# hybrid layer with modulated normalisation, two-direction chunked scan, pooling and gated projection

A Trainium2 kernel in Tile, and a series of changes to it. Each change is traced through the code, then its result is given.

The kernel first normalises and modulates the tokens into float16 high and low halves, and then loops over eight values of `j`, where `shifted` runs dense projections on the tensor engine and shifts them with the vector engine. Beside each projection, `beside` advances generators in `side` (`prep_kk`, `prep_v`, `prep_scan`) that prepare scan operands and store them in DRAM scratch. `gate_row` computes one quarter of the output gate row into `sGT`, accumulating in PSUM bank `B1`. Later phases run the chunked scan with pooling and gate work as filler, and then the output projection. Semaphores are generated from the accesses, and tiles of one tag share a fixed number of slots, so a first write that finds them all taken waits until an earlier tile of its tag has had its last access.

## The inputs

The reference program's inputs, by name, type and shape:

~~~text
x: float32 [1, 1024, 2048]
c: float32 [1, 2048]
ctx: float32 [1, 256, 2048]
c_ctx: float32 [2048]
norm_g: float32 [1, 2048]
w_ada: float32 [1, 2048, 6144]
b_ada: float32 [1, 6144]
w_in: float32 [1, 2048, 6400]
shift_mu: float32 [1, 2, 3328]
w0: float32 [1, 2, 1024]
w_up: float32 [1, 2, 64, 1024]
a0: float32 [1, 2, 1024]
a_up: float32 [1, 2, 64, 1024]
k_k: float32 [1, 1024]
k_a: float32 [1, 1024]
r_k: float32 [1, 16, 64]
lnx_g: float32 [1, 1024]
lnx_b: float32 [1, 1024]
w_pool: float32 [1, 4, 256, 256]
pool_scale: float32 [1, 1024]
w_out: float32 [1, 2048, 2048]
final_g: float32 [2048]
~~~

## The kernel

This version passes the check below. Parts that the changes do not touch are left out, as marked.

~~~python
from contextlib import ExitStack
import concourse.bass as bass
import concourse.tile as tile
from concourse import mybir
from concourse._compat import with_exitstack
F32 = mybir.dt.float32
F32R = mybir.dt.float32r
F16 = mybir.dt.float16
AF = mybir.ActivationFunctionType
ALU = mybir.AluOpType
PSUM = bass.MemoryType.PSUM
DRAM = bass.MemoryType.DRAM
D = 2048
NTOK = 1024
NCTX = 256
NALL = NTOK + NCTX
KT = 16
NP = 8
C = 64
NCH = NALL // C
CCH = NCTX // C
CDEC = 0.6065306597126334
HS = 8.0
WS = 64.0
HW = HS * WS
TWS = 64.0
DAS = 16.0
UPS = 16.0
RING = 10
BVS = 2
WRAW = 2
FILL0 = 10
SCT = (1, 3, 5, 7)
INVT = 9
HP_STEP = 800
HP_SIDE = 1000
SIDE0 = 0
HP_OUT = 200
ARB = 2
BKB = 4
SVB = 3
BTB = 2
FB = 2
QS = (1, 1, 1, 0, 0, 0, 0, 0, 0, 0, 0, 1)
WAB = 4
WRING = 5
WINDOWS = (2, 4, 8, 16)
SEGS = ((0, NCTX), (NCTX, NTOK))
PC_NORMG, PC_MU0, PC_MU1, PC_W0, PC_A0, PC_KK, PC_KA, PC_RK, PC_LG, PC_LB, PC_PS, PC_BADA = (
    0, 16, 42, 68, 84, 100, 108, 116, 124, 132, 140, 148)
NPAR = 148 + 48
@with_exitstack
def hybrid_layer_kernel(ctx: ExitStack, tc: tile.TileContext, I, out, dbg=None):
    nc = tc.nc
    mm = nc.tensor.matmul
    V, S, G = nc.vector, nc.scalar, nc.gpsimd
# ... lines 57 to 59 left out
    psum = ctx.enter_context(tc.tile_pool(name="psum", bufs=1, space=PSUM))
    cst = ctx.enter_context(tc.tile_pool(name="cst", bufs=1))
    dram = ctx.enter_context(tc.tile_pool(name="dram", bufs=1, space=DRAM))
    cnt = [0]
    def nm(s):
        cnt[0] += 1
        return f"{s}_{cnt[0]}"
    def bank(tag, bufs=1):
        return psum.tile([128, 512], F32, tag=tag, bufs=bufs, name=nm("ps"))
    def dense_bank():
        return bank("d0")
    sAR = dram.tile([4, NCH, 128, 2, 2, 2, C], F32, name="sAR")
    sBK = dram.tile([4, NCH, 128, 2, 2, 2, C], F32, name="sBK")
    sBV = dram.tile([NP, 128, NTOK], F32, name="sBV")
    sV = dram.tile([4, NCH, 2, C, 2, C], F32, name="sV")
    sG = dram.tile([8, 128, NTOK], F32, name="sG")
    sGT = dram.tile([1, D], F32, name="sGT")
    sM = dram.tile([16, 128, NTOK], F32, name="sM")
    par = cst.tile([128, NPAR], F32, name="par")
    idma(par, I["par"])
    ident = cst.tile([128, 128], F32, name="ident")
    idma(ident, I["ident"])
    cv = cst.tile([128, KT, 2], F32, name="cv")
    idma(cv, I["cvec"])
    eps_rms = cst.tile([128, 1], F32, name="eps_rms")
    V.memset(eps_rms, 1e-6)
    eps_ln = cst.tile([128, 1], F32, name="eps_ln")
    V.memset(eps_ln, 64e-5)
    cneg = cst.tile([128, 1], F32, name="cneg")
    V.memset(cneg, -0.5 * CDEC)
    cpos = cst.tile([128, 1], F32, name="cpos")
    V.memset(cpos, 0.5 * CDEC)
    PCt = cst.tile([128, 4, NCH, 2, 2], F32, name="PCt")
    def make_silu(pool):
        silu = pool.tile([128, KT, 32], F32, name=nm("silu"))
        th0 = pool.tile([128, KT, 2], F32, name=nm("th0"))
        V.memset(silu, 0.0)
        S.activation(th0, cv, AF.Tanh, scale=0.5)
        V.tensor_scalar(th0, th0, 1.0, 0.5, op0=ALU.add, op1=ALU.mult)
        V.tensor_tensor(silu[:, :, 0:2], cv, th0, ALU.mult)
        return silu
    c0s = cst.tile([128, 26], F32, name="c0s")
    V.tensor_tensor(c0s, par[:, PC_MU0:PC_MU0 + 26], par[:, PC_MU1:PC_MU1 + 26], ALU.add)
    V.tensor_scalar(c0s, c0s, -1.0 / HW, 1.0 / HW, op0=ALU.mult, op1=ALU.add)
    hw0 = cst.tile([128, 32], F32, name="hw0")
    V.tensor_scalar(hw0, par[:, PC_W0:PC_W0 + 32], 0.5, None, op0=ALU.mult)
    kah = cst.tile([128, 8], F32, name="kah")
    V.tensor_scalar(kah, par[:, PC_KA:PC_KA + 8], 0.5, None, op0=ALU.mult)
    kab = cst.tile([128, 8], F32, name="kab")
    V.tensor_scalar(kab, par[:, PC_KA:PC_KA + 8], -0.5, 1.0, op0=ALU.mult, op1=ALU.add)
    nrm = cst.tile([128, 16], F32, name="nrm")
    V.tensor_scalar(nrm, par[:, PC_NORMG:PC_NORMG + 16], HS, None, op0=ALU.mult)
    c0e = cst.tile([128, 2], F32, name="c0e")
    V.tensor_scalar(c0e, c0s[:, 24:26], HW, None, op0=ALU.mult)
    gsc = cst.tile([128, 32], F32, name="gsc")
    V.tensor_scalar(gsc, par[:, PC_RK:PC_RK + 32], 0.5 / HW, None, op0=ALU.mult)
    rks, lgs, lbs, pss = gsc[:, 0:8], gsc[:, 8:16], gsc[:, 16:24], gsc[:, 24:32]
    wp = ctx.enter_context(tc.tile_pool(name="wp", bufs=1))
    hlstack = ctx.enter_context(ExitStack())
    hl_pool = hlstack.enter_context(tc.tile_pool(name="hl", bufs=1))
    hhi = [hl_pool.tile([128, NTOK], F16, name=f"hhi{k}") for k in range(KT)]
    hlo = [hl_pool.tile([128, NTOK], F16, name=f"hlo{k}") for k in range(KT)]
    p1stack = ctx.enter_context(ExitStack())
    hc_pool = p1stack.enter_context(tc.tile_pool(name="hc", bufs=1, reuse_waits="tile"))
    chi = [hc_pool.tile([128, NCTX], F16, name=f"chi{k}") for k in range(KT)]
    clo = [hc_pool.tile([128, NCTX], F16, name=f"clo{k}") for k in range(KT)]
    def dense_w(jt, kq):
        return split_w(I["w_in"][jt, :, 4 * kq:4 * kq + 4, :])
    def split_w(src):
        raw = wp.tile([128, 4, 128], F32, tag="wraw", bufs=WRAW, name=nm("wraw"))
        dma(raw, src)
        whi = wp.tile([128, 4, 128], F16, tag="whi", bufs=WRING, name=nm("whi"))
        wlo = wp.tile([128, 4, 128], F16, tag="wlo", bufs=WRING, name=nm("wlo"))
        S.activation(whi, raw, AF.Copy, scale=WS)
        V.scalar_tensor_tensor(wlo, raw, WS, whi, op0=ALU.mult, op1=ALU.subtract)
        return whi, wlo
    def dense_mm(ps, part, kq, w):
        hi, lo, o, n = part
        for k in range(4):
            kt = 4 * kq + k
            mm(ps[:, :n], w[0][:, k, :], hi[kt][:, o:o + n], start=(kt == 0), stop=False)
            mm(ps[:, :n], w[0][:, k, :], lo[kt][:, o:o + n], start=False, stop=False)
            mm(ps[:, :n], w[1][:, k, :], hi[kt][:, o:o + n], start=False, stop=(kt == KT - 1))
    def dense_tile(jt, pss, parts):
        ws = []
        for i, (ps, part) in enumerate(zip(pss, parts)):
            for kq in range(4):
                if not i:
                    ws.append(dense_w(jt, kq))
                dense_mm(ps, part, kq, ws[kq])
                yield i if kq == 3 else None
    LAT = [(hhi, hlo, 0, 512), (hhi, hlo, 512, 512)]
    ALL = LAT + [(chi, clo, 0, 256)]
    heads = hc_pool.tile([128, 288], F32, name="heads")
    idma(heads, I["heads"])
    headr = hc_pool.tile([128, 256], F32R, name="headr")
    S.copy(headr, heads[:, 0:256])
    bones, hexp, hsum = headr[:, 0:128], headr[:, 128:256], heads[:, 256:288]
    sel = hc_pool.tile([128, 130], F32, name="sel")
    idma(sel, I["sel"])
    silu = make_silu(hc_pool)
    def mod_row(kt, wt, ps):
        g = kt % 4
        mm(ps[32 * g:32 * g + 32, :], silu[:, kt, :], wt, start=(kt < 4), stop=(kt >= 12))
    with ExitStack() as p0:
        xp = p0.enter_context(tc.tile_pool(name="xp", bufs=1))
        wap = p0.enter_context(tc.tile_pool(name="wap", bufs=3))
        xs = [xp.tile([128, NALL], F32, name=f"xs{k}") for k in range(KT)]
# ... lines 168 to 170 left out
        ones = xp.tile([128, 128], F32, name="ones")
# ... lines 172 to 183 left out
        modc = xp.tile([128, 32, 2], F32, name="modc")
        shp = xp.tile([128, KT, 2], F32, name="shp")
        rstd = hc_pool.tile([128, NALL + 4], F32, tag="k", bufs=2, name="rstd")
        banks = [[bank(t) for t in ("d0", "d1", "A0")], [bank(t) for t in ("A1", "B0", "DY")]]
        def weights(tiles, q):
            return [dense_w(jt, q) for jt in tiles]
        def quarter(ws, q):
            for k in range(2):
                for ps, part in zip(banks[k], ALL):
                    dense_mm(ps, part, q, ws[k])
        def mod(w, room=None):
            ps = bank(("B1", "XU")[w % 2])
            for kt in range(KT):
                wt = room[kt].bitcast(F32) if room else wap.tile([128, 512], F32, tag="wa", bufs=WAB, name=nm("wa"))
                dma(wt, I["w_ada"][w, kt // 4, :, kt % 4])
                mod_row(kt, wt, ps)
            rows = wp.tile([128, 512], F32, tag="f", bufs=FB, name=nm("rows"))
            S.copy(rows, ps)
            for i in range(4):
                mm(ps[:, 2 * i:2 * i + 2], rows[:, 128 * i:128 * i + 128], sel[:, 0:2], start=True, stop=True)
            V.tensor_tensor(
                modc[:, 4 * w:4 * w + 4, :], ps[:, 0:8].rearrange("p (a b) -> p a b", b=2),
                par[:, PC_BADA + 4 * w:PC_BADA + 4 * w + 4].unsqueeze(2).broadcast_to([128, 4, 2]), ALU.add)
        def segments(q):
            for kt in range(4 * q, 4 * q + 4):
                yield kt, 1, xs[kt][:, 0:NCTX], rstd[:, 0:NCTX], chi[kt], clo[kt]
                yield kt, 0, xs[kt][:, NCTX:NALL], rstd[:, NCTX:NALL], hhi[kt], hlo[kt]
        def scaled(q):
            mc = modc[:, 16 + 4 * q:20 + 4 * q, :]
            V.scalar_tensor_tensor(mc, mc, 1.0, nrm[:, 4 * q:4 * q + 4].unsqueeze(2).broadcast_to([128, 4, 2]),
                                   op0=ALU.add, op1=ALU.mult)
            for kt, which, xv, rv, hi, lo in segments(q):
                V.scalar_tensor_tensor(xv, xv, modc[:, 16 + kt, which:which + 1], rv, op0=ALU.mult, op1=ALU.mult)
                S.copy(hi, xv)
                V.tensor_tensor(lo, xv, hi, ALU.subtract)
        def moved(q):
            V.tensor_scalar(shp[:, 4 * q:4 * q + 4, :], modc[:, 4 * q:4 * q + 4, :], HS, None, op0=ALU.mult)
            for kt, which, xv, rv, hi, lo in segments(q):
                sh = shp[:, kt, which:which + 1]
                S.activation(hi, xv, AF.Identity, bias=sh)
                V.scalar_tensor_tensor(lo, xv, sh, hi, op0=ALU.add, op1=ALU.subtract)
        mod(4, hhi[0:8] + hlo[0:8])
        for i, (o, n) in enumerate(chunks):
            ps = banks[0][i]
            V.tensor_tensor(sqa[0][i][:, :n], sqa[0][i][:, :n], sqa[1][i][:, :n], ALU.add)
            mm(ps[:, :n], ones, sqa[0][i][:, :n], start=True, stop=True)
            S.activation(rstd[:, o:o + n], ps[:, :n], AF.Sqrt, bias=eps_rms, scale=1.0 / D)
            V.reciprocal(rstd[:, o:o + n], rstd[:, o:o + n])
        ws = weights((24, 25), 0)
        scaled(0)
        for q in range(1, 4):
            mod(4 + q)
            quarter(ws, q - 1)
            ws = weights((24, 25), q)
            scaled(q)
        mod(0)
        quarter(ws, 3)
        ws = weights((8, 16), 0)
        moved(0)
        early = []
        for k in range(2):
            u = hc_pool.tile([128, NALL + 4], F32, tag="k", bufs=2, name=nm("ue"))
            for i, (o, n) in enumerate(((258, 512), (770, 512), (1, 256))):
                S.activation(u[:, o:o + n], banks[k][i][:, :n], AF.Copy, scale=1.0 / HW)
            early.append(u)
        banks = [[bank(t) for t in ("d0", "d1", "A0")], [bank(t) for t in ("A1", "B0", "DY")]]
        for q in range(1, 4):
            mod(q)
            quarter(ws, q - 1)
            ws = weights((8, 16), q)
            moved(q)
        eb = hc_pool.tile([128, 2, 2], F32, name="eb")
        for k in range(2):
            ps = bank(("B1", "XU")[k])
            for kq in range(4):
                wt = wap.tile([128, 512], F32, tag="wa", bufs=WAB, name=nm("we"))
                dma(wt.rearrange("p (k c) -> p k c", k=4), I["w_in"][24 + k, :, 4 * kq:4 * kq + 4, :])
                for g in range(4):
                    mm(ps[:, 0:2], wt[:, 128 * g:128 * g + 128], shp[:, 4 * kq + g, :],
                       start=(kq + g == 0), stop=(kq + g == 6))
            V.tensor_scalar(eb[:, k, :], ps[:, 0:2], 1.0 / HS, None, op0=ALU.mult)
        quarter(ws, 3)
    p1 = p1stack.enter_context(tc.tile_pool(name="p1", bufs=1, reuse_waits="tile"))
    def shift(jt, u, s, so=0, with_ctx=True):
        for uo, (sp, n) in ((1, SEGS[0]), (258, SEGS[1])):
            if sp == 0 and not with_ctx:
                continue
            sv = s[:, so + sp:so + sp + n]
            V.scalar_tensor_tensor(sv, u[:, uo - 1:uo - 1 + n], par[:, PC_MU0 + jt:PC_MU0 + jt + 1], sv,
                                   op0=ALU.mult, op1=ALU.add)
            V.scalar_tensor_tensor(sv, u[:, uo + 1:uo + 1 + n], par[:, PC_MU1 + jt:PC_MU1 + jt + 1], sv,
                                   op0=ALU.mult, op1=ALU.add)
    def edges(u):
        for i in (0, 257, 1282):
            G.memset(u[:, i:i + 1], 0.0)
    def shifted(jt, s, with_ctx=True, pss=None, tags=("d0", "d1", "A0")):
        u = p1.tile([128, NALL + 4], F32, tag="u", name=nm("u"))
        edges(u)
        parts = ALL if with_ctx else LAT
        gen = range(3)
        if pss is None:
            pss = [bank(t) for t in tags[:len(parts)]]
            gen = dense_tile(jt, pss, parts)
        so = 0 if with_ctx else -NCTX
        places = ((258, NCTX), (770, NCTX + 512), (1, 0))
        for i in gen:
            if i is not None:
                n = parts[i][3]
                uo, sp = places[i]
                S.activation(u[:, uo:uo + n], pss[i][:, :n], AF.Copy, scale=1.0 / HW)
                S.activation(s[:, so + sp:so + sp + n], pss[i][:, :n], AF.Copy, scale=c0s[:, jt:jt + 1])
            yield
        shift(jt, u, s, so, with_ctx)
        yield
    def run(gen):
        for _ in gen:
            pass
    lora = [[p1.tile([128, NALL], F16, name=f"lora{k}{d}") for d in range(2)] for k in range(2)]
    for k in range(2):
        s, u = p1.tile([128, NALL], F32, tag="A", name=nm("s")), early[k]
        edges(u)
        for w, (uo, (sp, n)) in enumerate(((258, SEGS[1]), (1, SEGS[0]))):
            S.activation(u[:, uo:uo + n], u[:, uo:uo + n], AF.Identity, bias=eb[:, k, w:w + 1])
            S.activation(s[:, sp:sp + n], u[:, uo:uo + n], AF.Copy, scale=c0e[:, k:k + 1])
        shift(24 + k, u, s)
        if k == 0:
            S.activation(s, s, AF.Tanh)
        sc = TWS if k == 0 else DAS
        hi = p1.tile([128, NALL], F16, tag="th", name=nm("lhi"))
        lo = p1.tile([128, NALL], F16, tag="vt", name=nm("llo"))
        S.activation(hi, s, AF.Copy, scale=sc)
        V.scalar_tensor_tensor(lo, s, sc, hi, op0=ALU.mult, op1=ALU.subtract)
        for d in range(2):
            dma(lora[k][d][0:64, :], hi[64 * d:64 * d + 64, :])
            dma(lora[k][d][64:128, :], lo[64 * d:64 * d + 64, :])
    d1 = p1.tile([128, 5, 65], F32, name="d1")
    V.memset(d1, 0.0)
    V.memset(d1[:, :, 0:1], 1.0)
    def rev(ap):
        return ap[:, ::-1]
    def ch(ap):
        return ap.rearrange("p (c t) -> p c t", t=C)
    def lora_weights(j):
        ur = p1.tile([128, 4, 128], F32, tag="bv", name=nm("ur"))
        for k in range(2):
            for d in range(2):
                for h in range(2):
                    dma(ur[64 * h:64 * h + 64, 2 * k + d, :], I["w_up" if k == 0 else "a_up"][d][:, 128 * j:128 * j + 128])
        uhi = p1.tile([128, 4, 128], F16, tag="uhi", name=nm("uhi"))
        ulo = p1.tile([128, 4, 128], F16, tag="ulo", name=nm("ulo"))
        S.activation(uhi, ur, AF.Copy, scale=UPS)
        V.scalar_tensor_tensor(ulo, ur, UPS, uhi, op0=ALU.mult, op1=ALU.subtract)
        return uhi, ulo
    def prep_kk(j, kx, c):
        tmp = p1.tile([128, NALL], F32, tag="A", name=nm("sqk"))
        S.activation(tmp, kx, AF.Square, scale=par[:, PC_KK + j:PC_KK + j + 1])
        psn = bank("A1")
        for g in range(4):
            mm(psn[32 * g:32 * g + 32, 0:320], hsum, tmp[:, 320 * g:320 * g + 320], start=True, stop=True)
        yield
        rn = p1.tile([128, 320], F32, tag="rn", name=nm("rn"))
        rnh = p1.tile([128, 320], F32R, tag="rnh", name=nm("rnh"))
        rnl = p1.tile([128, 320], F32R, tag="rnl", name=nm("rnl"))
        S.activation(rn, psn[:, 0:320], AF.Sqrt, scale=4.0)
        V.tensor_scalar(rn, rn, 2e-12, None, op0=ALU.max)
        V.reciprocal(rn, rn)
        S.copy(rnh, rn)
        V.tensor_tensor(rnl, rn, rnh.bitcast(F32), ALU.subtract)
        yield
        kkh = c["kkh"] = p1.tile([128, NALL], F32, tag="kkh", name=nm("kkh"))
        for g in range(4):
            psr = bank("A1" if g % 2 else "B0")
            gs = slice(32 * g, 32 * g + 32)
            mm(psr[:, 0:320], hexp[gs, :], rnh[gs, :], start=True, stop=False)
            mm(psr[:, 0:320], hexp[gs, :], rnl[gs, :], start=False, stop=True)
            sl = slice(320 * g, 320 * g + 320)
            V.scalar_tensor_tensor(kkh[:, sl], kx[:, sl], par[:, PC_KK + j:PC_KK + j + 1], psr[:, 0:320],
                                   op0=ALU.mult, op1=ALU.mult)
        yield
    def prep_v(j, vx):
        Q, p = j // 2, j % 2
        vt = p1.tile([128, 10, 2, C], F32, tag="vt", name=nm("vt"))
        for i0, n in ((0, 4), (4, 4), (8, 2)):
            psr = bank("B0")
            for i in range(i0, i0 + n):
                nc.tensor.transpose(psr[:, 128 * (i - i0):128 * (i - i0) + 128], vx[:, 128 * i:128 * i + 128], ident)
            S.copy(vt[:, i0:i0 + n].rearrange("p i h c -> p (i h c)"), psr[:, :128 * n])
            yield
        for half in range(2):
            for h in range(2):
                Q7(sV[Q, half::2, h, :, p, :].rearrange("c t v -> t c v"), vt[64 * half:64 * half + 64, :, h, :])
        yield
    def prep_scan(j, kx, vx, rx, c):
# ... lines 377 to 380 left out
        for d in range(2):
            def order(ap, o, n):
                return rev(ap[:, o:o + n]) if d else ap[:, o:o + n]
            outs = []
            for k in range(2):
                th = p1.tile([128, NALL], F32, tag="th" if k == 0 else f"ta{d}", name=nm("th"))
                for o, n, base in ((0, 256, 0), (256, 512, 256), (768, 512, 256)):
                    psz = bank("XU" if k == 0 else "DY")
                    mm(psz[:, :n], uhi[:, 2 * k + d, :], lora[k][d][:, o:o + n], start=True, stop=False)
                    mm(psz[:, :n], ulo[:, 2 * k + d, :], lora[k][d][:, o:o + n], start=False, stop=True)
                    if d == 0:
                        dst = th[:, o:o + n]
# ... lines 393 to 395 left out
                    S.activation(dst, psz[:, :n], AF.Tanh, bias=hw0[:, 16 * k + 8 * d + j:16 * k + 8 * d + j + 1],
                                 scale=0.5 / (UPS * (TWS if k == 0 else DAS)))
                outs.append(th)
                yield
            th, ta = outs
            W = p1.tile([128, NCH, 65], F32, tag="W", name=nm("W"))
            IW = p1.tile([128, NCH, 65], F32, tag="IW", name=nm("IW"))
            G.memset(W[:, :, 0:1], 0.0)
            G.memset(IW[:, :, 0:1], 0.0)
            S.activation(W[:, :, 1:65], ch(th), AF.Exp, bias=cneg, scale=-0.5 * CDEC)
            S.activation(IW[:, :, 1:65], ch(th), AF.Exp, bias=cpos, scale=0.5 * CDEC)
            for t in (W, IW):
                for i in range(4):
# ... lines 409 to 412 left out
            BK = p1.tile([128, NCH, 2, C], F32, tag="BK", name=nm("BK"))
            tb = p1.tile([128, NALL], F32, tag="A", name=nm("tb"))
            for o, n in SEGS:
                V.scalar_tensor_tensor(tb[:, o:o + n], ta[:, o:o + n], 1.0, order(kkh, o, n), op0=ALU.add, op1=ALU.mult)
            V.tensor_tensor(BK[:, :, 0, :], ch(tb), IW[:, :, 1:65], ALU.mult)
            S.activation(ta, ta, AF.Identity, bias=kab[:, j:j + 1], scale=kah[:, j:j + 1])
            for o, n in SEGS:
                V.tensor_tensor(ta[:, o:o + n], ta[:, o:o + n], order(kx, o, n), ALU.mult)
# ... lines 421 to 425 left out
            A = p1.tile([128, NALL], F32, tag="A", name=nm("A"))
# ... lines 427 to 430 left out
            R = p1.tile([128, NTOK], F32, tag="R", name=nm("R"))
# ... lines 432 to 434 left out
            Q8(sAR[Q, CCH:NCH, :, 1, p, d].rearrange("c q t -> q c t"), ch(R))
            kds.append(ta)
            yield
        kd = p1.tile([128, NTOK], F32, tag="R", name=nm("kds"))
        V.tensor_tensor(kd, kds[0][:, NCTX:NALL], rev(kds[1][:, NCTX:NALL]), ALU.add)
        V.scalar_tensor_tensor(kd, kd, rks[:, j:j + 1], rx, op0=ALU.mult, op1=ALU.mult)
        kdh = p1.tile([128, NTOK], F32R, tag="kkh", name=nm("kdh"))
        kdl = p1.tile([128, NTOK], F32R, tag="A", name=nm("kdl"))
        S.copy(kdh, kd)
        V.tensor_tensor(kdl, kd, kdh.bitcast(F32), ALU.subtract)
        yield
        bv = p1.tile([128, NTOK], F32, tag="bv", name=nm("bv"))
        for i in range(2):
            psb = bank(("B1", "A1")[i])
            mm(psb, bones, kdh[:, 512 * i:512 * i + 512], start=True, stop=False)
            mm(psb, bones, kdl[:, 512 * i:512 * i + 512], start=False, stop=True)
            V.tensor_tensor(bv[:, 512 * i:512 * i + 512], psb, vx[:, NCTX + 512 * i:NCTX + 512 * i + 512], ALU.mult)
        Q9(sBV[j], bv)
        yield
    silu2 = hc_pool.tile([128, KT, 32], F16, name="silu2")
    V.memset(silu2, 0.0)
    S.activation(silu2[:, :, 0], silu[:, :, 0], AF.Copy, scale=HS)
    V.scalar_tensor_tensor(silu2[:, :, 1], silu[:, :, 0], HS, silu2[:, :, 0], op0=ALU.mult, op1=ALU.subtract)
    def gate_row(q):
        ps = bank("B1")
        for kt in range(KT):
            ws = split_w(I["w_ada"][8 + q, kt // 4, :, kt % 4].rearrange("p (a b) -> p a b", a=4))
            g = kt % 4
            for n in range(2):
                mm(ps[32 * g:32 * g + 32, :], silu2[:, kt, :], ws[n].rearrange("p a b -> p (a b)"),
                   start=(kt < 4 and n == 0), stop=(kt >= 12 and n == 1))
        rows = wp.tile([128, 512], F32, tag="f", bufs=FB, name=nm("rows"))
        S.copy(rows, ps)
        ps = bank("B1")
        mm(ps[0:32, :], sel[:, 2:34], rows, start=True, stop=True)
        gt = wp.tile([1, 512], F32, tag="f", bufs=FB, name=nm("gt"))
        bg = wp.tile([1, 512], F32, tag="f", bufs=FB, name=nm("bg"))
        dma(bg, I["b_gt"][0:1, 512 * q:512 * q + 512])
        V.scalar_tensor_tensor(gt, ps[0:1, :], 1.0 / HW, bg, op0=ALU.mult, op1=ALU.add)
        dma(sGT[0:1, 512 * q:512 * q + 512], gt)
    side = []
    def advance():
        while side:
            if next(side[0], side) is not side:
                return
            side.pop(0)
    def beside(gen):
        for n, _ in enumerate(gen):
            if n >= SIDE0:
                advance()
    def drain():
        while side:
            advance()
    for j in range(NP):
        held = {}
        pre = banks if j == 0 else (None, None)
        kx = hc_pool.tile([128, NALL + 4], F32, tag="k", bufs=2, name=nm("k"))[:, 0:NALL]
        beside(shifted(8 + j, kx, pss=pre[0]))
        drain()
        vx = p1.tile([128, NALL], F32, tag="v", name=nm("v"))
        side.append(prep_kk(j, kx, held))
        beside(shifted(16 + j, vx, pss=pre[1]))
        side.append(prep_v(j, vx))
        rx = p1.tile([128, NTOK], F32, tag="r", name=nm("r"))
        beside(shifted(j, rx, with_ctx=False, tags=("XU", "B1") if j == 0 else ("d0", "d1")))
        side.append(prep_scan(j, kx, vx, rx, held))
        if j < 4:
            gate_row(j)
    drain()
    p1stack.close()
    with ExitStack() as p2s:
        p2 = p2s.enter_context(tc.tile_pool(name="p2", bufs=1, reuse_waits="tile"))
        mask = p2.tile([128, 2, 2, 128], F32, name="mask")
        idma(mask, I["mask"])
        rc = p2.tile([128, 4, C], F32, name="rc")
        idma(rc, I["rc"])
        up = p2.tile([128, 8, 80], F32, name="up")
        G.memset(up, 0.0)
        def lat_tile(jt):
            pss = [bank("d0"), bank("d1")]
            for i in dense_tile(jt, pss, LAT):
                if i is None:
                    yield None
                else:
                    yield i, pss[i]
        def silu_gate(ps):
            sg = wp.tile([128, 512], F32, tag="f", bufs=FB, name=nm("sg"))
            S.activation(sg, ps, AF.Tanh, scale=0.5 / HW)
            V.scalar_tensor_tensor(sg, sg, 1.0, ps, op0=ALU.add, op1=ALU.mult)
            return sg
        def gate_tile(idx, jt):
            for x in lat_tile(jt):
                if x is None:
                    yield
                    continue
                i, ps = x
                Q3(sG[idx, :, 512 * i:512 * i + 512], silu_gate(ps))
                yield
        def pool_tile(jj, z):
            g = jj // 2
            win = WINDOWS[g]
            for x in lat_tile(34 + jj):
# ... lines 537 to 539 left out
                i, ps = x
                S.activation(up[:, :, 8:72], ps.rearrange("p (r t) -> p r t", t=C), AF.Copy, scale=1.0 / HW)
                a = p2.tile([128, 8, 80], F32, tag="pa", name=nm("pa"))
                V.tensor_tensor(a[:, :, 1:80], up[:, :, 0:79], up[:, :, 1:80], ALU.add)
                lo, hi, half = 1, 79, 1
                while 2 * half < win:
                    b = p2.tile([128, 8, 80], F32, tag="pb" if half != 2 else "pa", name=nm("pb"))
# ... lines 547 to 550 left out
                V.tensor_tensor(zv, a[:, :, 8:72], rc[:, g].unsqueeze(1).broadcast_to([128, 8, C]), ALU.mult)
                V.tensor_tensor(zv, zv, up[:, :, 8:72], ALU.subtract)
                yield
        def pool_group(g):
            zs = [p2.tile([128, NTOK], F32, tag=f"z{k}", name=nm("z")) for k in range(2)]
            for k in range(2):
                yield from pool_tile(2 * g + k, zs[k])
            for m in range(2):
                wpool = p2.tile([128, 2, 128], F32, tag="wpool", name=nm("wpool"))
                dma(wpool, I["w_pool"][:, g, :, 128 * m:128 * m + 128])
                for x in lat_tile(42 + 2 * g + m):
                    if x is None:
# ... lines 563 to 566 left out
                    for k in range(2):
                        mm(ps, wpool[:, k, :], zs[k][:, 512 * i:512 * i + 512], start=(k == 0), stop=(k == 1))
                    V.scalar_tensor_tensor(sg, ps, pss[:, 2 * g + m:2 * g + m + 1], sg, op0=ALU.mult, op1=ALU.mult)
                    Q2(sM[8 + 2 * g + m, :, 512 * i:512 * i + 512], sg)
                    yield
        def filler():
            def gates(*ms):
                for m in ms:
                    yield from gate_tile(m, 26 + m)
                    gates_done[0] += 1
            for g in range(4):
                yield from gates(2 * g, 2 * g + 1)
                yield from pool_group(g)
        gates_done = [0]
        NFILL = 24 * 10
        st8 = {}
        hss = [slice(64 * h, 64 * h + 64) for h in range(2)]
        def get(Q, g):
            if (Q, g) not in st8:
                st8[(Q, g)] = dict(SUV=[], NA=[], MR=[], BKt=[])
            return st8[(Q, g)]
        def scores(Q, g, s):
# ... lines 589 to 591 left out
            AR = p2.tile([128, ns, 2, 2, C], F32, tag="AR", bufs=ARB, name=nm("AR"))
            BK = p2.tile([128, 2, 2, 128], F32, tag="BK", bufs=BKB, name=nm("BK"))
            dma(BK.rearrange("q p d x -> q (p d x)"), sBK[Q, c].rearrange("q p d s t -> q (p d s t)"))
            dma(AR.rearrange("q a p d t -> q (a p d t)"), sAR[Q, c, :, 0:ns].rearrange("q a p d t -> q (a p d t)"))
            NA = p2.tile([128, 2, 2, 2, C], F32, tag="NA", bufs=RING, name=nm("NA"))
            MR = None
            if g:
                MR = p2.tile([128, 2, 2, 2, C], F32, tag="MR", bufs=RING, name=nm("MR"))
            b["NA"].append(NA)
            b["MR"].append(MR)
            ps = [bank(f"A{h}") for h in range(2)]
            for p in range(2):
                for d in range(2):
                    u = 2 * p + d
                    for h in range(2):
                        hs = hss[h]
                        mm(ps[h][:, 64 * ns * u:64 * ns * (u + 1)], BK[hs, p, d, :], AR[hs, :, p, d, :], start=True, stop=True)
            for h in range(2):
                pv = ps[h][:, 0:256 * ns].rearrange("q (p d a t) -> q p d a t", p=2, d=2, a=ns)
                V.tensor_tensor(NA[:, h], pv[:, :, :, 0, :],
                                mask[:, h, :, 0:64].unsqueeze(1).broadcast_to([128, 2, 2, C]), ALU.mult)
            if s == 0:
                b["dn"] = dram.tile([2, 2, 4, 4, 32, 32], F32, tag="dn", bufs=3, name=nm("dn"))
# ... lines 615 to 624 left out
        def inverse(Q, g):
            b = get(Q, g)
            c0 = CCH * g
            NA = b["NA"]
            TTf = p2.tile([128, 32, 32], F32, tag="TT", bufs=2, name=nm("TT"))
            TT = TTf[0:64]
            idma(TT.rearrange("q a b -> q (a b)"), b["dn"].rearrange("k h c u s t -> (k h c u) (s t)"))
            T = p2.tile([128, 16, C], F32, tag="T", bufs=2, name=nm("T"))
# ... lines 633 to 635 left out
            for s in range(30, 0, -1):
                n = 31 - s
                tm = p2.tile([64, s, n], F32, tag="tm", name=nm("tm"))
# ... lines 639 to 646 left out
            dt = dram.tile([2, 2, 16, 32, 32], F32, tag="dt", bufs=2, name=nm("dt"))
            dtt = dram.tile([2, 16, 32, 32], F32, tag="dtt", bufs=2, name=nm("dtt"))
            idma(dtt.rearrange("h u s t -> (h u) (s t)"), T1c.rearrange("q a b -> q (a b)"))
            idma(dt.rearrange("k h u s t -> (k h u) (s t)"), TT.rearrange("q a b -> q (a b)"))
            T1 = p2.tile([128, 16, 32], F32, tag="T1", name=nm("T1"))
# ... lines 652 to 657 left out
            yield
            ps = bank("B0")
            for u in range(16):
                for h in range(2):
                    s, p, d = u // 4, (u // 2) % 2, u % 2
                    mm(ps[64 * h + 32:64 * h + 64, 32 * u:32 * u + 32], NA[s][64 * h:64 * h + 32, h, p, d, 32:64],
                       T1[64 * h:64 * h + 32, u, :], start=True, stop=True)
            Rp = p2.tile([128, 16, 32], F32, tag="T1", name=nm("Rp"))
# ... lines 666 to 668 left out
            yield
            ps = bank("B1")
            for u in range(16):
                for h in range(2):
                    r0 = 64 * h + 32
                    mm(ps[64 * h:64 * h + 32, 32 * u:32 * u + 32], Rp[r0:r0 + 32, u, :], T[r0:r0 + 32, u, 32:64],
                       start=True, stop=True)
            for h in range(2):
                S.copy(T[64 * h:64 * h + 32, :, 32:64], ps[64 * h:64 * h + 32, :].rearrange("q (u t) -> q u t", t=32))
            yield
        def load_step(Q, g, s):
            b = get(Q, g)
            SUV = p2.tile([128, 2, 2, 2, C], F32, tag="SUV", bufs=SVB, name=nm("SUV"))
            c = CCH * g + s
            for h in range(2):
                for d in range(2):
                    cn = c if d == 0 else CCH - 1 - c if c < CCH else NCH - 1 + CCH - c
                    QV[d](SUV[hss[1 - h], h, :, d, :], sV[Q, cn, h])
            b["SUV"].append(SUV)
            for h in range(2):
                dma(b["NA"][s][hss[h], h].rearrange("q p d t -> q (p d) t"),
                    sAR[Q, c, hss[h], 0].rearrange("q p d t -> q (p d) t"))
            if c < NCH - 1:
                BK = p2.tile([128, 2, 2, 128], F32, tag="BK", bufs=BKB, name=nm("BK"))
                dma(BK.rearrange("q p d x -> q (p d x)"), sBK[Q, c].rearrange("q p d s t -> q (p d s t)"))
                BKt = p2.tile([128, 2, 2, 2, C], F32, tag="BKt", bufs=BTB, name=nm("BKt"))
                pst = bank(f"B{c % 2}")
                for u in range(4):
                    nc.tensor.transpose(pst[:, 128 * u:128 * u + 128], BK[:, u // 2, u % 2, :], ident)
                S.copy(BKt.rearrange("q p d h t -> q (p d h t)"), pst)
                b["BKt"].append(BKt)
            if g:
                R = p2.tile([128, 2, 2, C], F32, tag="R", bufs=2, name=nm("R"))
                dma(R.rearrange("q p d t -> q (p d t)"), sAR[Q, CCH * g + s, :, 1].rearrange("q p d t -> q (p d t)"))
                b["R"] = b.get("R", []) + [R]
        def step(Q, g, s, nxt, carry):
            b = get(Q, g)
            NA, SUV, T = b["NA"][s], b["SUV"][s], b["T"]
            MR = b["MR"][s]
            c = CCH * g + s
            first, last = c == 0, c == NCH - 1
            if first:
                S0 = p2.tile([128, 4, C], F32, tag="S", bufs=2, name=nm("S"))
# ... lines 712 to 716 left out
            XU = bank("XU")
            for p in range(2):
                for d in range(2):
                    u = 2 * p + d
                    for h in range(2):
                        mm(XU[hss[h], 64 * u:64 * u + 64], NA[:, h, p, d, :], SUV[:, h, p, d, :], start=True, stop=True)
            Xs = p2.tile([128, 4, C], F32, tag="Xs", name=nm("Xs"))
            V.tensor_copy(Xs.rearrange("q u v -> q (u v)"), XU[:, 0:256])
# ... lines 725 to 730 left out
            for p in range(2):
                for d in range(2):
                    u = 2 * p + d
                    for h in range(2):
                        mm(XU[hss[h], 256 + 64 * u:320 + 64 * u], T[hss[h], 4 * s + u, :], Xs[hss[h], u, :], start=True, stop=True)
            for h in range(2):
                V.tensor_copy(SUV[hss[h], h].rearrange("q p d v -> q (p d v)"), XU[hss[h], 256:512])
            yield
            DY = bank("DY")
            if not last:
                BKt = b["BKt"][s]
                for p in range(2):
                    for d in range(2):
                        u = 2 * p + d
                        for h in range(2):
                            mm(DY[hss[h], 64 * u:64 * u + 64], BKt[:, p, d, h, :], SUV[:, h, p, d, :], start=True, stop=True)
                tmp = p2.tile([128, 4, C], F32, tag="St", name=nm("St"))
                V.tensor_tensor(tmp.rearrange("q u v -> q (u v)"), DY[:, 0:256], S0.rearrange("q u v -> q (u v)"), ALU.add)
                Sn = p2.tile([128, 4, C], F32, tag="S", bufs=2, name=nm("S"))
# ... lines 750 to 756 left out
            def outputs():
                R = b["R"][s]
# ... lines 759 to 767 left out
                if i < 8 and i % 2 == 0:
                    m = (6 - i) // 2
                    ys[m] = p2.tile([128, 2, 2, 2, C], F32, tag=f"y{m}", name=nm("y"))
# ... lines 771 to 787 left out
        def finish(Q, m, y):
# ... lines 789 to 794 left out
            for src in (sBV, sG):
                t = p2.tile([128, 2, 2, 128], F32, tag="bvs", bufs=BVS, name=nm("bvs"))
# ... lines 797 to 799 left out
            mean = p2.tile([128, 8], F32, tag="mean", name=nm("mean"))
            rs = p2.tile([128, 8], F32, tag="rs", name=nm("rs"))
# ... lines 802 to 806 left out
            sq = p2.tile([128, 8, C], F32, tag="mxn", name=nm("sqy"))
# ... lines 808 to 818 left out
            mx = p2.tile([128, 2, 2, 128], F32, tag="mxn", name=nm("mx"))
# ... lines 820 to 832 left out
        def pump(target):
            while done[0] < min(target, NFILL):
                next(fill, None)
                done[0] += 1
# ... lines 837 to 846 left out
        def fin_tick():
            while fins:
                if next(fins[0], StopIteration) is not StopIteration:
                    return
                fins.pop(0)
# ... lines 852 to 878 left out
    with ExitStack() as p3s:
        p3 = p3s.enter_context(tc.tile_pool(name="p3", bufs=1, reuse_waits="tile"))
        sets = (("d0", "d1", "A0", "A1"), ("XU", "DY", "B0", "B1"))
        order = [(k + 8) % KT for k in range(KT)]
        def mix_tiles(hf, ks):
            for k in ks:
                raw = p3.tile([128, 512], F32, tag="mraw", bufs=3, name=nm("mraw"))
                (Q4 if k >= 8 else Q5)(raw, sM[k, :, 512 * hf:512 * hf + 512])
                a = p3.tile([128, 512], F32R, tag=f"mhi{k}", name=nm("mhi"))
                b = p3.tile([128, 512], F32R, tag=f"mlo{k}", name=nm("mlo"))
                S.copy(a, raw)
                V.tensor_tensor(b, raw, a.bitcast(F32), ALU.subtract)
                mix[k] = (a, b)
        def project(q, ks, tiles=range(4)):
# ... lines 893 to 895 left out
            for k in ks:
                raw = p3.tile([128, 512], F32, tag="wo", bufs=4, name=nm("wo"))
                Q6(raw, I["w_out"][q, k])
                whi = p3.tile([128, 512], F32R, tag="wohi", bufs=4, name=nm("wohi"))
                wlo = p3.tile([128, 512], F32R, tag="wolo", bufs=4, name=nm("wolo"))
# ... lines 901 to 907 left out
        def residual(hf, q, tiles=range(4)):
            cs = slice(512 * q, 512 * q + 512)
            for t in tiles:
                tok0 = 512 * hf + 128 * t
                xt = p3.tile([128, 512], F32, tag="xr", bufs=4, name=nm("xr"))
                dma(xt, I["x"][tok0:tok0 + 128, cs])
                V.tensor_tensor(ts[t][:, cs], banks[q, t], gtb[:, cs], ALU.mult)
                V.tensor_tensor(ts[t][:, cs], ts[t][:, cs], xt, ALU.add)
                sq = p3.tile([128, 512], F32, tag="sqo", name=nm("sqo"))
                S.activation(sq, ts[t][:, cs], AF.Square, accum_out=ssq[:, t, q:q + 1])
                if q < 3:
                    V.tensor_tensor(ts[t][:, cs], ts[t][:, cs], fgb[:, cs], ALU.mult)
        def normalise(hf, ts, ssq, tiles=range(4)):
            t0, t1 = tiles[0], tiles[-1] + 1
            rs = p3.tile([128, 4], F32, tag="rso", bufs=2, name=nm("rso"))[:, t0:t1]
# ... lines 923 to 934 left out
        for hf in range(2):
# ... lines 936 to 941 left out
            if hf == 0:
                gtb = p3.tile([128, D], F32, name="gtb")
                fgb = p3.tile([128, D], F32, name="fgb")
# ... lines 945 to 949 left out
            ts = [p3.tile([128, D], F32, tag=f"t{i}", name=nm("t")) for i in range(4)]
            ssq = p3.tile([128, 4, 4], F32, tag="ssq", bufs=2, name=nm("ssq"))
# ... lines 952 to 969 left out
def layout(x, c, ctx, c_ctx, norm_g, w_ada, b_ada, w_in, shift_mu, w0, w_up, a0, a_up,
           k_k, k_a, r_k, lnx_g, lnx_b, w_pool, pool_scale, w_out, final_g):
    import numpy as np
    def cols(a, n):
        return np.asarray(a).reshape(n, 128).T
    L = {}
# ... lines 976 to 1023 left out
def kernel(**inputs):
# ... lines 1025 to 1029 left out
    for name, a in layout(**inputs).items():
        a = np.ascontiguousarray(a)
        arrays[f"in_{name}"] = a
        I[name] = nc.dram_tensor(f"in_{name}", a.shape, mybir.dt.from_np(a.dtype), kind="ExternalInput").ap()
    o = nc.dram_tensor("out_0", (NTOK, D), F32, kind="ExternalOutput").ap()
# ... lines 1035 to 1039 left out
~~~

## The check

Each version is built for the chip and then run in the instruction-level simulator with its race detector on. The run must end, and the outputs must be finite and agree with the reference within bounds. A version can fail by a data race (a PSUM bank conflict among them), a semaphore race, a deadlock, NaN or inf, wrong values, a read of memory that it has not written, or a refusal by the build. The simulator fills memory that was never written with NaN and refuses most reads of bytes that still belong to an earlier tile. Tile gives a tile its slot at its first write; tiles of one tag take their slots in the order in which the code first writes them, while other ready work may be reordered; a deadlock over slots is found when the kernel is built.

## Change 1, to the kernel above

~~~diff
--- before.py
+++ after.py
@@ -445,7 +445,7 @@
         yield
         bv = p1.tile([128, NTOK], F32, tag="bv", name=nm("bv"))
         for i in range(2):
-            psb = bank(("B1", "A1")[i])
+            psb = bank(("A1", "B0")[i])
             mm(psb, bones, kdh[:, 512 * i:512 * i + 512], start=True, stop=False)
             mm(psb, bones, kdl[:, 512 * i:512 * i + 512], start=False, stop=True)
             V.tensor_tensor(bv[:, 512 * i:512 * i + 512], psb, vx[:, NCTX + 512 * i:NCTX + 512 * i + 512], ALU.mult)
@@ -458,11 +458,17 @@
     def gate_row(q):
         ps = bank("B1")
         for kt in range(KT):
-            ws = split_w(I["w_ada"][8 + q, kt // 4, :, kt % 4].rearrange("p (a b) -> p a b", a=4))
+            wt = wp.tile([128, 512], F32, tag="f", bufs=FB, name=nm("wg"))
+            dma(wt, I["w_ada"][8 + q, kt // 4, :, kt % 4])
+            ws = [p1.tile([128, 512], F16, tag=t, name=nm("wgs")) for t in ("rnh", "rnl")]
+            S.activation(ws[0], wt, AF.Copy, scale=WS)
+            G.tensor_scalar(wt, wt, WS, None, op0=ALU.mult)
+            G.tensor_tensor(ws[1], wt, ws[0], ALU.subtract)
             g = kt % 4
             for n in range(2):
-                mm(ps[32 * g:32 * g + 32, :], silu2[:, kt, :], ws[n].rearrange("p a b -> p (a b)"),
+                mm(ps[32 * g:32 * g + 32, :], silu2[:, kt, :], ws[n],
                    start=(kt < 4 and n == 0), stop=(kt >= 12 and n == 1))
+            yield
         rows = wp.tile([128, 512], F32, tag="f", bufs=FB, name=nm("rows"))
         S.copy(rows, ps)
         ps = bank("B1")
@@ -472,7 +478,9 @@
         dma(bg, I["b_gt"][0:1, 512 * q:512 * q + 512])
         V.scalar_tensor_tensor(gt, ps[0:1, :], 1.0 / HW, bg, op0=ALU.mult, op1=ALU.add)
         dma(sGT[0:1, 512 * q:512 * q + 512], gt)
-    side = []
+        yield
+    side, started = [], []
+    gates = (None for q in range(4) for _ in gate_row(q))
     def advance():
         while side:
             if next(side[0], side) is not side:
@@ -482,6 +490,8 @@
         for n, _ in enumerate(gen):
             if n >= SIDE0:
                 advance()
+            if started:
+                next(gates, None)
     def drain():
         while side:
             advance()
@@ -497,10 +507,10 @@
         side.append(prep_v(j, vx))
         rx = p1.tile([128, NTOK], F32, tag="r", name=nm("r"))
         beside(shifted(j, rx, with_ctx=False, tags=("XU", "B1") if j == 0 else ("d0", "d1")))
+        started.append(j)
         side.append(prep_scan(j, kx, vx, rx, held))
-        if j < 4:
-            gate_row(j)
     drain()
+    run(gates)
     p1stack.close()
     with ExitStack() as p2s:
         p2 = p2s.enter_context(tc.tile_pool(name="p2", bufs=1, reuse_waits="tile"))
~~~

The change turns `gate_row` into a generator that `beside` advances once `started` is non-empty, splits its weights through tags `f`, `rnh` and `rnl`, and moves the `bv` banks to `A1` and `B0`. Two things are to be checked: whether no other `B1` tile is first written while a row accumulates in `ps`, and whether the `rnh` and `rnl` slots shared with `prep_kk` always come free.

`started` stays empty until the third `beside` of `j == 0` has ended, so the `shifted` call with `tags=("XU", "B1")` writes and reads its `B1` bank in code before any gate step. Afterwards `shifted` takes `d0`, `d1` and `A0`, while `prep_kk`, `prep_v` and the `bv` product take `A1` and `B0`. Of the printed lines in the loop only `gate_row` still writes `B1`. Its starts at `kt < 4` fall in four quadrants, and the Trainium skill's page "PSUM — Partial Sum Buffer" says that a start clears status bits only in the quadrants written. Each sum stays whole until `S.copy(rows, ps)`.

`rnh` and `rnl` have one slot each. `prep_kk` writes them in its second part and reads them in its third; between the two, a gate step asks for both slots and waits. The third part needs `kx`, `hexp`, `A1`, `B0` and the `kkh` slot, none held by a gate step, so it runs and frees them. A gate pair is read within its own step, so the next `prep_kk` waits only for earlier code.

Verdict: it passes the check.

Result: the version passed the check.

## Change 2, on top of change 1

~~~diff
--- before.py
+++ after.py
@@ -458,15 +458,10 @@
     def gate_row(q):
         ps = bank("B1")
         for kt in range(KT):
-            wt = wp.tile([128, 512], F32, tag="f", bufs=FB, name=nm("wg"))
-            dma(wt, I["w_ada"][8 + q, kt // 4, :, kt % 4])
-            ws = [p1.tile([128, 512], F16, tag=t, name=nm("wgs")) for t in ("rnh", "rnl")]
-            S.activation(ws[0], wt, AF.Copy, scale=WS)
-            G.tensor_scalar(wt, wt, WS, None, op0=ALU.mult)
-            G.tensor_tensor(ws[1], wt, ws[0], ALU.subtract)
+            ws = split_w(I["w_ada"][8 + q, kt // 4, :, kt % 4].rearrange("p (a b) -> p a b", a=4))
             g = kt % 4
             for n in range(2):
-                mm(ps[32 * g:32 * g + 32, :], silu2[:, kt, :], ws[n],
+                mm(ps[32 * g:32 * g + 32, :], silu2[:, kt, :], ws[n].rearrange("p a b -> p (a b)"),
                    start=(kt < 4 and n == 0), stop=(kt >= 12 and n == 1))
             yield
         rows = wp.tile([128, 512], F32, tag="f", bufs=FB, name=nm("rows"))
~~~

The change makes the interleaved `gate_row` take its weight halves from `split_w` again, through `wraw`, `whi` and `wlo`, in place of tags `f`, `rnh` and `rnl`. Two things are to be checked: whether the `WRING` slots of `whi` and `wlo` suffice while `dense_tile` keeps four pairs live, and whether `B1` belongs to `gate_row` alone from a row's first matmul to its copy.

`WRING = 5` gives `whi` and `wlo` five slots each. `dense_tile` writes four pairs during its first part and reads them until its last, so at most four dense pairs have readers still to come. A gate step calls `split_w` once, and both matmuls on that pair stand before the step's `yield`. Four dense pairs and one gate pair make five, and the next `dense_tile` writes its first pair after the previous one has issued its last reads. `wraw` is read only inside `split_w`, so its two slots suffice. Every first write waits for readers that stand earlier in the code.

`B1` is written in the printed lines of the loop by `shifted` at `j == 0`, which ends before `started.append(j)`, and by `gate_row`; the `bv` banks are `A1` and `B0`. A row writes `ps` in its first step, adds through its sixteenth and copies it with `S.copy(rows, ps)` in its seventeenth, before the second `ps` is written. `gates` finishes one row before opening the next, so no other tile asks for the bank in between.

Verdict: it passes the check.

Result: the version passed the check.

## Change 3, to the kernel above

~~~diff
--- before.py
+++ after.py
@@ -472,7 +472,9 @@
         dma(bg, I["b_gt"][0:1, 512 * q:512 * q + 512])
         V.scalar_tensor_tensor(gt, ps[0:1, :], 1.0 / HW, bg, op0=ALU.mult, op1=ALU.add)
         dma(sGT[0:1, 512 * q:512 * q + 512], gt)
+        yield
     side = []
+    gates = (None for q in range(4) for _ in gate_row(q))
     def advance():
         while side:
             if next(side[0], side) is not side:
@@ -482,6 +484,8 @@
         for n, _ in enumerate(gen):
             if n >= SIDE0:
                 advance()
+            if n % 2:
+                next(gates, None)
     def drain():
         while side:
             advance()
@@ -498,9 +502,8 @@
         rx = p1.tile([128, NTOK], F32, tag="r", name=nm("r"))
         beside(shifted(j, rx, with_ctx=False, tags=("XU", "B1") if j == 0 else ("d0", "d1")))
         side.append(prep_scan(j, kx, vx, rx, held))
-        if j < 4:
-            gate_row(j)
     drain()
+    run(gates)
     p1stack.close()
     with ExitStack() as p2s:
         p2 = p2s.enter_context(tc.tile_pool(name="p2", bufs=1, reuse_waits="tile"))
~~~

The change ends `gate_row` with a `yield` and runs one whole row at each odd step of `beside`, with `run(gates)` after the loop, in place of one call for each `j` below 4. Two things are to be checked: whether each row's `B1` tiles are finished before `shifted` takes `B1` at `j == 0`, and whether the `whi` and `wlo` slots suffice for a whole row wherever one is run.

Each `next(gates, None)` runs one `gate_row(q)` to its only `yield`, so a row is issued whole. At `j == 0` the first two `shifted` calls receive `pre[0]` and `pre[1]`, loop over `range(3)` and yield four times each. The passes `n == 1` and `n == 3` give two rows per call, so rows 0 to 3 stand before the third `beside`, where `tags=("XU", "B1")` is used. In each row the first `ps` ends with `S.copy(rows, ps)` and the second with the `V.scalar_tensor_tensor` that writes `gt`. The one `B1` slot is therefore free for the next row, for `shifted` and for `psb`.

With `range(3)` neither of those calls reaches `dense_w`, and the pairs used by `quarter(ws, 3)` have their readers earlier in the code. The five `whi` and `wlo` slots serve only gate pairs there, and each of the 16 pairs of a row is read by the two matmuls of its own `kt`. Four rows write four times 512 values, all of `sGT`; `run(gates)` finds nothing left.

Verdict: it passes the check.

Result: the version passed the check.

## Change 4, on top of change 3

~~~diff
--- before.py
+++ after.py
@@ -445,7 +445,7 @@
         yield
         bv = p1.tile([128, NTOK], F32, tag="bv", name=nm("bv"))
         for i in range(2):
-            psb = bank(("B1", "A1")[i])
+            psb = bank(("A1", "B0")[i])
             mm(psb, bones, kdh[:, 512 * i:512 * i + 512], start=True, stop=False)
             mm(psb, bones, kdl[:, 512 * i:512 * i + 512], start=False, stop=True)
             V.tensor_tensor(bv[:, 512 * i:512 * i + 512], psb, vx[:, NCTX + 512 * i:NCTX + 512 * i + 512], ALU.mult)
@@ -463,6 +463,7 @@
             for n in range(2):
                 mm(ps[32 * g:32 * g + 32, :], silu2[:, kt, :], ws[n].rearrange("p a b -> p (a b)"),
                    start=(kt < 4 and n == 0), stop=(kt >= 12 and n == 1))
+            yield
         rows = wp.tile([128, 512], F32, tag="f", bufs=FB, name=nm("rows"))
         S.copy(rows, ps)
         ps = bank("B1")
@@ -502,8 +503,9 @@
         rx = p1.tile([128, NTOK], F32, tag="r", name=nm("r"))
         beside(shifted(j, rx, with_ctx=False, tags=("XU", "B1") if j == 0 else ("d0", "d1")))
         side.append(prep_scan(j, kx, vx, rx, held))
+        if j < 4:
+            gate_row(j)
     drain()
-    run(gates)
     p1stack.close()
     with ExitStack() as p2s:
         p2 = p2s.enter_context(tc.tile_pool(name="p2", bufs=1, reuse_waits="tile"))
~~~

The change yields after every `kt` step of `gate_row`, moves the `bv` banks to `A1` and `B0`, restores the call `gate_row(j)` and removes `run(gates)`. Two things are to be checked: whether the steps taken in `beside` complete all four quarters of `sGT`, and whether `shifted` at `j == 0` can get `B1` without waiting on gate steps that need its own `whi` and `wlo` slots.

A row takes 17 steps, so four rows take 68. Odd passes give 2 + 2 + 4 = 8 steps at `j == 0` and 6 + 6 + 4 = 16 at each later `j`, 120 in all. The code therefore covers every quarter without `run(gates)`; the restored `gate_row(j)` only makes objects that nobody iterates.

Row 0 writes `ps` in `B1` in the first `beside`. `shifted(0)` first writes its own `B1` bank at `n == 4`, after six steps, and must wait for `S.copy(rows, ps)` in step 17. Until then it keeps four of the five `whi` slots, because its second part still reads them, and it keeps the one `u` slot.

The first `beside` of `j == 1` ends at step 14. Before the pair of step 15, `shifted(17)` asks for two pairs. Its first takes the fifth slot and waits for `d0`, held by the bank of `shifted(9)`, which must be copied into a `u` that waits for the `u` of `shifted(0)`. That one waits for `B1`, and the circle is closed.

Verdict: it deadlocks.

Result: the version deadlocked.

~~~text
DeadlockException: Deadlock detected!
Tile W_319_2270 (needed by I-2272, InstMemset from kernel.py::403) is waiting for a slot of tag 'W' of pool 'p1' (bufs=1); all of that tag's slots are held by W_296_2138.
Tile ps_239_1849 (needed by I-1961, InstMatmult from kernel.py::140) is waiting for a slot of tag 'B1' of pool 'psum' (bufs=1); all of that tag's slots are held by ps_211_1757.
Tile u_269_2030 (needed by I-2031, InstMemset from kernel.py::278) is waiting for a slot of tag 'u' of pool 'p1' (bufs=1); all of that tag's slots are held by u_237_1844.
Tile IW_471_3109 (needed by I-3111, InstMemset from kernel.py::404) is waiting for a slot of tag 'IW' of pool 'p1' (bufs=1); all of that tag's slots are held by IW_448_2977.
[cut]
~~~

## Change 5, on top of change 1

~~~diff
--- before.py
+++ after.py
@@ -490,7 +490,7 @@
         for n, _ in enumerate(gen):
             if n >= SIDE0:
                 advance()
-            if started:
+            if n % 2:
                 next(gates, None)
     def drain():
         while side:
~~~

The change makes `beside` advance `gates` at every odd step from the first `shifted` on, where it advanced them at every step once `started` was non-empty. Two things are to be checked: whether `shifted` at `j == 0` can get `B1` when a row of `gate_row` may be open there, and whether the `rnh` and `rnl` tiles of `prep_kk` and `gate_row` get their slots without a cycle.

At `j == 0` the `beside` calls have 4, 4 and 9 passes, and odd passes issue 2, 2 and 4 gate steps. Row 0 writes `ps` in `B1` in the first call and holds it until `S.copy(rows, ps)` in step 17. `shifted(0)`, with `tags=("XU", "B1")`, first writes its `B1` bank at `n == 4` of the third call, after six steps. The tag has one slot, so that matmul waits for step 17.

The first `beside` of `j == 1` issues steps 9 to 14. Step 15 comes at `n == 1` of the second, just after `prep_kk` for `j == 1` writes `rnh` and `rnl` in the code. By tag order the pair of step 15 waits for those tiles. They derive from `kx` of `shifted(9)`, whose `edges(u)` needs the single `u` slot. The `u` of `shifted(0)` holds it until `shift` has read it, and part of that `u` comes from the `B1` bank. So `B1` waits for row 0, row 0 for `rnh`, `rnh` for `kx`, `kx` for `u`, and `u` for `B1`.

Verdict: it deadlocks.

Result: the version deadlocked.

~~~text
DeadlockException: Deadlock detected!
Tile W_319_2281 (needed by I-2283, InstMemset from kernel.py::403) is waiting for a slot of tag 'W' of pool 'p1' (bufs=1); all of that tag's slots are held by W_296_2147.
Tile ps_239_1853 (needed by I-1967, InstMatmult from kernel.py::140) is waiting for a slot of tag 'B1' of pool 'psum' (bufs=1); all of that tag's slots are held by ps_211_1757.
Tile u_269_2038 (needed by I-2039, InstMemset from kernel.py::278) is waiting for a slot of tag 'u' of pool 'p1' (bufs=1); all of that tag's slots are held by u_237_1848.
Tile whi_351_2462 (needed by I-2464, InstActivation from kernel.py::133) is waiting for a slot of tag 'whi' of pool 'wp' (bufs=5); all of that tag's slots are held by whi_241_1856, whi_246_1881, whi_253_1914, whi_257_1936, whi_346_2437.
[cut]
~~~
